# A change to a kernel

A Trainium2 kernel in raw Bass. Each change is traced through the code before it is run; then its result is given, and at the end why.

## The inputs

From the reference program:

~~~python
D_MODEL = 1024
BATCH = 1
SEQ = 1024
DEPTH = 1
DEC_BATCH = 8
DEC_SEQ = 4
PAST_LEN = 1024
PAGE_SIZE = 128
A_HEADS = 8
A_HD = 64
A_QK = 2 * A_HD
A_DV = 2 * A_HD
ROPE_THETA = 10000.0
Q_BLOCK = 128
B_HEADS = 8
B_DK = 128
B_DV = 128
CONV_W = 4
DN_CHUNK = 64
D_FF = 2816
NORM_EPS = 1e-6
A_Q_WIDTH = A_HEADS * A_QK
A_V_WIDTH = A_HEADS * A_DV
B_K_WIDTH = B_HEADS * B_DK
B_V_WIDTH = B_HEADS * B_DV
CONV_CH = 2 * B_K_WIDTH + B_V_WIDTH
IN_SPLITS = (A_Q_WIDTH, A_Q_WIDTH, A_V_WIDTH, CONV_CH, B_V_WIDTH, B_HEADS, B_HEADS, D_MODEL, D_MODEL)
D_IN = sum(IN_SPLITS)
kernel_name = "hybrid_diffattn_gdn_macaron_step"
~~~

The reference program's inputs, by name, type and shape:

~~~text
x_prompt: float32 [1, 1024, 1024]
x_sample: float32 [8, 4, 1024]
cache_k: float32 [1, 80, 128, 8, 128]
cache_v: float32 [1, 80, 128, 8, 128]
state_conv: float32 [1, 8, 3, 3072]
state_delta: float32 [1, 8, 8, 128, 128]
page_table: int32 [8, 8]
ffn1_pre_norm: float32 [1, 1024]
ffn1_w_in: float32 [1, 1024, 5632]
ffn1_w_out: float32 [1, 2816, 1024]
ffn1_post_norm: float32 [1, 1024]
mix_pre_norm: float32 [1, 1024]
w_in: float32 [1, 1024, 9232]
conv_w: float32 [1, 4, 3072]
lambda_q1: float32 [1, 64]
lambda_k1: float32 [1, 64]
lambda_q2: float32 [1, 64]
lambda_k2: float32 [1, 64]
attn_subln: float32 [1, 128]
a_log: float32 [1, 8]
dt_bias: float32 [1, 8]
delta_norm: float32 [1, 128]
w_a_out: float32 [1, 1024, 1024]
w_b_out: float32 [1, 1024, 1024]
w_o: float32 [1, 1024, 1024]
mix_post_norm: float32 [1, 1024]
ffn2_pre_norm: float32 [1, 1024]
ffn2_w_in: float32 [1, 1024, 5632]
ffn2_w_out: float32 [1, 2816, 1024]
ffn2_post_norm: float32 [1, 1024]
~~~

## The kernel

This version passes the check below. Parts that the changes do not touch are left out, as marked.

~~~python
from contextlib import ExitStack
import numpy as np
import concourse.bass as bass
from concourse import mybir
ALU = mybir.AluOpType
ACT = mybir.ActivationFunctionType
F32 = mybir.dt.float32
F32R = mybir.dt.float32r
I32 = mybir.dt.int32
AX = mybir.AxisListType
P = 128
D = 1024
KT = D // P
# ... lines 14 to 18 left out
CH = T // 3
# ... lines 20 to 46 left out
C_SAME = C_MNEW + NB * NS
C_EPS = C_SAME + NS
C_COS = C_EPS + 4
NCONST = C_COS
NROPE = 2 * T
def shape_constants():
# ... lines 53 to 74 left out
    c[:, C_EPS] = EPS
    c[:, C_EPS + 1] = 4.0 * EPS
# ... lines 77 to 108 left out
def attention_heads(nc, m, w_in, o_hi_dram, o_lo_dram, gates, k_prompt, v_prompt, k_sample, v_sample, cache_k, cache_v, page_table):
# ... lines 110 to 130 left out
        after = {6: (3, 4, 5, 6, 7), 3: (5, 6), 0: ()}[extra]
# ... lines 132 to 154 left out
    with ExitStack() as ctx:
        sem = semaphores(nc, ctx, "at_")
# ... lines 157 to 255 left out
        def _(act):
# ... lines 257 to 259 left out
            def take(h, par, g):
                u, c = divmod(g, 3)
                n, k, (kind, x) = unit_of(h, par, u)
                bank = bank_of(h, k, g)
                wait(act, proj_mm, 3 * n + c - 5)
                if kind in "qk":
# ... lines 266 to 271 left out
                    for q in range(4):
                        dst = rotx[32 * q:32 * q + 32, g % 2, :]
                        src = m.ps[32 * (q ^ 1):32 * (q ^ 1) + 32, bank, 0:CH]
                        ins = nc.scalar.mul(dst, src, HD ** -0.5 if kind == "q" else 1.0)
                        ins.then_inc(rot_done, 1)
                elif kind == "v":
                    if h is not None:
                        act.wait_ge(filled, NF * h + 6)
                    nc.scalar.copy(v_raw[:, cols(c)], m.ps[:, bank, 0:CH]).then_inc(v_raw_done, 1)
                else:
# ... lines 282 to 284 left out
                    nc.scalar.copy(gb[:, s, cols(c)], m.ps[:, bank, 0:CH]).then_inc(gate_taken, 1)
# ... lines 286 to 305 left out
            def head(h, par, more):
                fb, ab = NF * h + 6, NA * h + 3
                placed, tail = slots(h)
                def value(i):
# ... lines 310 to 317 left out
                    nc.scalar.activation(dst[:, i, :], m.ps[:, 6 + order[f] % 2, 0:P], ACT.Copy,
                                         scale=inv[:, i % 2, 0:1]).then_inc(moved_act, 1)
                    act.wait_ge(moved_act, ab + by_act[f] + 1)
                    nc.scalar.activation(o_sq[:, :], dst[:, i, :], ACT.Square, accum_out=sums[:, i:i + 1]).then_inc(scaled, 1)
                for i in range(TT + 1):
                    if i < TT:
                        for a in range(2):
# ... lines 325 to 329 left out
                            nc.scalar.activation(pr[:, i % 2, a, 0:(i + 1) * P],
                                                 m.ps[:, 2 + 2 * a:4 + 2 * a, :].rearrange("p b k -> p (b k)")[:, 0:(i + 1) * P],
                                                 ACT.Exp, bias=nmax[:, i % 2, a:a + 1],
# ... lines 333 to 338 left out
                if more:
                    rows(h + 1, 1 - par)
                    act.wait_ge(scaled, TT * h + TT)
                    nc.scalar.activation(o_ln[:, :], o_ss[:, 0, :], ACT.Ln, scale=1.0 / P, bias=m.cst[:, C_EPS:C_EPS + 1]).then_inc(out_ln, 1)
                    act.wait_ge(out_ln, h + 1)
                    nc.scalar.activation(o_rs[:, :], o_ln[:, :], ACT.Exp, scale=-0.5).then_inc(out_rstd, 1)
                if tail is not None:
                    take(h, par, tail)
                if more:
                    for n in range(2):
# ... lines 349 to 352 left out
                        nc.scalar.activation(o_hi[:, n * 512:(n + 1) * 512], m.ps[:, 6 + order[f] % 2, :], ACT.Copy,
                                             scale=subln[:, 0:1]).then_inc(out_hi, 1)
# ... lines 355 to 357 left out
        def _(dve):
            def rotate_odd(g):
# ... lines 360 to 364 left out
                nc.vector.tensor_tensor(qk[:, 0, u, cols(c)], rotx[:, 1, :], cosx[:, 1, :], ALU.add).then_inc(roped_odd, 1)
# ... lines 366 to 413 left out
            def head(h, par, more):
                fb, db = NF * h + 6, ND * h + 3
                placed, tail = slots(h)
                for i in range(TT + 1):
                    if i < TT:
                        for a in range(2):
# ... lines 420 to 422 left out
                            nc.vector.tensor_tensor(s[:, i * P:(i + 1) * P], s[:, i * P:(i + 1) * P], m.cst[:, C_CAUS:C_CAUS + P],
                                                    ALU.add).then_inc(masked, 1)
# ... lines 425 to 441 left out
                    if i < TT:
                        dve.wait_ge(exp_done, 2 * TT * h + 2 * i + 2)
                        wait(dve, scaled, TT * h + i - 1)
                        nc.vector.reciprocal(inv[:, i % 2, :], den[:, i % 2, :]).then_inc(inv_done, 1)
# ... lines 446 to 449 left out
                        nc.vector.scalar_tensor_tensor(out=pr[:, i % 2, 0, 0:(i + 1) * P], in0=pr[:, i % 2, 1, 0:(i + 1) * P],
                                                       scalar=ratio[:, i % 2:i % 2 + 1], in1=pr[:, i % 2, 0, 0:(i + 1) * P],
                                                       op0=ALU.mult, op1=ALU.add).then_inc(mixed, 1)
# ... lines 453 to 474 left out
        def _(pool):
# ... lines 476 to 479 left out
            def rotate(h, par, g):
# ... lines 481 to 489 left out
                nc.gpsimd.tensor_tensor(qk[:, par, u, cols(c)], rotx[:, g % 2, :], cosx[:, g % 2, :], ALU.add).then_inc(roped, 1)
# ... lines 491 to 532 left out
        def _(pe):
# ... lines 534 to 542 left out
            def group(h, par, g):
                u, c = divmod(g, 3)
                n, k, (kind, x) = unit_of(h, par, u)
                bank = bank_of(h, k, g)
# ... lines 547 to 559 left out
                for f in range(KT):
                    w = slice(f * P, (f + 1) * P)
                    for i, (a, b) in enumerate(((m.w_hi, m.p_hi), (m.w_hi, m.p_lo), (m.w_lo, m.p_hi))):
                        mm = nc.tensor.matmul(m.ps[:, bank, 0:CH], a[:, k, w], b[:, f, cols(c)],
# ... lines 564 to 660 left out
def attention_sample(nc, m, cache_k, cache_v, o_dram, w_in):
# ... lines 662 to 667 left out
    with ExitStack() as ctx:
        sem = semaphores(nc, ctx, "sa_", m.keys_in + m.vals_in + [m.last_gate, m.gates_in])
# ... lines 670 to 741 left out
        def _(act):
# ... lines 743 to 751 left out
            def exps(n):
                act.wait_ge(neg_max, n + 1)
                wait(act, combined, n - 1)
                nc.scalar.activation(pr[:, n % 2, 0:PAST], m.ps[:, 4:6, :].rearrange("p b k -> p (b k)"), ACT.Exp,
                                     bias=nmax[:, n % 2:n % 2 + 1], accum_out=den[:, 0:1]).then_inc(exp_done, 1)
                nc.scalar.activation(pr[:, n % 2, PAST:PAST + NS], sn[:, 0:NS], ACT.Exp, bias=nmax[:, n % 2:n % 2 + 1],
# ... lines 758 to 760 left out
            nc.scalar.activation(m.o_ss[:, 1, :], m.o_ss[:, 0, :], ACT.Ln, scale=1.0 / P, bias=m.cst[:, C_EPS:C_EPS + 1]).then_inc(head_ln, 1)
            act.wait_ge(head_ln, 1)
            nc.scalar.activation(m.o_ss[:, 2, :], m.o_ss[:, 1, :], ACT.Exp, scale=-0.5).then_inc(head_rs, 1)
# ... lines 764 to 788 left out
        def _(dve):
# ... lines 790 to 793 left out
            def maxima(n):
# ... lines 795 to 797 left out
                nc.vector.tensor_tensor(sn[:, 0:NS], m.ps[:, 7, 0:NS], m.cst[:, C_MNEW + b * NS:C_MNEW + (b + 1) * NS], ALU.add).then_inc(masked, 1)
# ... lines 799 to 807 left out
            def weights(n):
                dve.wait_ge(exp_done, 2 * n + 2)
                nc.vector.tensor_tensor(sn[:, NS + 1:NS + 2], den[:, 0:1], den[:, 1:2], ALU.add).then_inc(den_done, 1)
                dve.wait_ge(den_done, n + 1)
                nc.vector.reciprocal(inv[:, 0:1], sn[:, NS + 1:NS + 2]).then_inc(inv_done, 1)
# ... lines 813 to 952 left out
def delta_heads(nc, m, w_in, w_next, gc_dram, oa_hi_dram, oa_lo_dram, oa_dram, o_dram, state, conv_prompt, conv_sample, delta_prompt, delta_sample):
    with ExitStack() as ctx:
        sem = semaphores(nc, ctx, "dl_")
        s_sq, s_summed, s_log, s_scale, s_normed, s_gained, s_stored = (
            sem("row_" + n) for n in ("sq", "summed", "log", "scale", "normed", "gained", "stored"))
# ... lines 958 to 979 left out
        row_in, row_hi, row_lo, s_high, s_low = (sem("row_" + n) for n in ("in", "hi", "lo", "s_high", "s_low"))
# ... lines 981 to 1010 left out
        with ExitStack() as early:
            s_hi, s_lo = (early.enter_context(nc.sbuf_tensor("dl_rows_" + n, [P, H * NS], F32R)) for n in ("hi", "lo"))
# ... lines 1013 to 1136 left out
        def _(act):
# ... lines 1138 to 1140 left out
            def take(h, kind, c, weights=True):
                n, k = unit(h, kind)
                bank = (k + c) % 2
                act.wait_ge(proj_mm, 3 * n + c + 1)
                if last(h) and kind == "q":
# ... lines 1146 to 1149 left out
                    nc.scalar.copy(xc[:, 0, cols(c)], m.ps[:, bank, 0:CH]).then_inc(taken, 1)
                    nc.scalar.copy(m.p_hi[:, H - 1, cols(c)], xc[:, 1, cols(c)]).then_inc(row_hi, 1)
                elif last(h):
                    if kind == "z" and c == 0:
                        act.wait_ge(q_scaled, 2 * h + 2)
                    nc.scalar.copy(m.acc_early[:, {"z": KT - 1, "k": 0, "v": 1}[kind], cols(c)], m.ps[:, bank, 0:CH]).then_inc(taken, 1)
                elif kind == "z":
                    if c == 0:
                        wait(act, out_done, 16 * h)
                    nc.scalar.activation(zs[:, cols(c)], m.ps[:, bank, 0:CH], ACT.Silu).then_inc(taken, 1)
                else:
# ... lines 1161 to 1164 left out
                    if c < 2:
                        nc.scalar.copy(xc[:, u, 3 + c * CH:3 + (c + 1) * CH], m.ps[:, bank, 0:CH]).then_inc(taken, 1)
                    else:
                        nc.scalar.copy(xc[:, u, 3 + 2 * CH:3 + LP], m.ps[:, bank, 0:LP - 2 * CH])
                        nc.scalar.copy(sample_cols(xc[:, u, :])[:, :, 3:7],
                                       m.ps[:, bank, LP - 2 * CH:CH].rearrange("p (b l) -> p b l", l=LS)).then_inc(taken, 1)
# ... lines 1171 to 1177 left out
            def first():
# ... lines 1179 to 1182 left out
                nc.scalar.activation(g_lg, g_lg, ACT.Ln, bias=m.cst[0:H, C_ONE:C_ONE + 1]).then_inc(g_logged, 1)
                act.wait_ge(s_summed, 1)
                nc.scalar.activation(rows_log, m.ps[:, 5, 0:H * NS], ACT.Ln, scale=1.0 / P, bias=m.cst[:, C_EPS:C_EPS + 1]).then_inc(s_log, 1)
# ... lines 1186 to 1201 left out
                nc.scalar.activation(rows_scale, rows_log, ACT.Exp, scale=-0.5).then_inc(s_scale, 1)
# ... lines 1203 to 1208 left out
            def out_root(h):
                act.wait_ge(o_eps, h + 1)
                nc.scalar.activation(ssq[:, 3, :, 1], ssq[:, 3, :, 0], ACT.Sqrt, scale=1.0 / P).then_inc(o_root, 1)
            def head(h):
# ... lines 1213 to 1242 left out
                nc.scalar.activation(ssq[:, 1, :, 1], ssq[:, 0, :, 1], ACT.Sqrt, bias=m.cst[:, C_EPS:C_EPS + 1]).then_inc(rooted, 1)
# ... lines 1244 to 1328 left out
        def _(dve):
# ... lines 1330 to 1346 left out
            def product(x, u, i):
                wgt = m.convw[:, bass.ds(x + u * H, 1), :].rearrange("p o w -> p (o w)")
                dve.wait_ge(conv_done, 12 * x + 4 * u + i)
                nc.vector.scalar_tensor_tensor(out=cs[:, u, 0:CO], in0=xc[:, u, i:i + CO], scalar=wgt[:, i:i + 1], in1=cs[:, u, 0:CO],
                                               op0=ALU.mult, op1=ALU.add).then_inc(conv_done, 1)
# ... lines 1352 to 1359 left out
            def row_norm(x, h):
                a, b = 4 * x, 4 * x + PARTS[x][0]
                if x == 0:
                    dve.wait_ge(o_root, h + 1)
                    nc.vector.reciprocal(ssq[:, 3, :, 1], ssq[:, 3, :, 1]).then_inc(o_rs, 1)
# ... lines 1365 to 1374 left out
            def first():
# ... lines 1376 to 1381 left out
                nc.vector.tensor_scalar(g_x[0:H, :].rearrange("p (c t) -> p c t", c=3), m.ps[0:H, 2:5, 0:CH], m.alog[0:H, 1:2], None, ALU.add).then_inc(g_shifted, 1)
# ... lines 1383 to 1385 left out
                nc.vector.scalar_tensor_tensor(out=g_na, in0=g_x[0:H, :], scalar=0.0, in1=g_lg, op0=ALU.max, op1=ALU.add).then_inc(g_soft, 1)
# ... lines 1387 to 1422 left out
            def head(h):
                more = not last(h)
                inner = not (isinstance(h, int) and h == 0)
                def sums(x):
                    a, b = 4 * x, 4 * x + PARTS[x][0]
                    dve.wait_ge(squared, 3 * h + x + 1)
                    nc.vector.tensor_reduce(ssq[:, 0, a:b, :], sqs[:, a:b, :, :], AX.X, ALU.add).then_inc(sum_sq, 1)
                def scale_columns():
                    dve.wait_ge(sum_sq, 3 * h + 3)
                    nc.vector.tensor_scalar(sc[:, QE, :], ssq[:, 0, :, 0], EPS * P * P, EPS * EPS * P * P, ALU.mult, ALU.add)
                    dve.wait_ge(staged, h + 1)
                    dve.wait_ge(rooted, h + 1)
                    nc.vector.reciprocal(sc[:, RS, :], ssq[:, 1, :, 1]).then_inc(scales, 1)
# ... lines 1436 to 1543 left out
                for t in range(TT):
# ... lines 1545 to 1548 left out
                    else:
                        dve.wait_ge(s_done, TT * h + t)
                        dve.wait_ge(o_mm, TT * h + t + 1)
                        nc.vector.scalar_tensor_tensor(out=st[:, :], in0=st[:, :], scalar=col[:, K_EGT, t:t + 1],
                                                       in1=m.ps[:, 6, 0:P],
                                                       op0=ALU.mult, op1=ALU.add).then_inc(s_done, 1)
# ... lines 1555 to 1559 left out
                    if t in (3, 5):
# ... lines 1561 to 1563 left out
                        nc.vector.tensor_tensor(sts[:, 4 * g:4 * g + 4, :], sts[:, 4 * g:4 * g + 4, :], bank4(3 + 4 * g, 4, P), ALU.add).then_inc(s_done_s, 1)
# ... lines 1565 to 1585 left out
                nc.vector.tensor_tensor(ssq[:, 3, :, 0], ssq[:, 3, :, 0], sc[:, QE, :], ALU.add).then_inc(o_eps, 1)
# ... lines 1587 to 1657 left out
        def _(pe):
# ... lines 1659 to 1662 left out
            def piece(h, kind, c, i=0, of=1):
# ... lines 1664 to 1669 left out
                lo, hi = len(terms) * i // of, len(terms) * (i + 1) // of
                for j in range(lo, hi):
# ... lines 1672 to 1913 left out
def ffn_units(nc, m, sem, w_in, w_out, d_hid, first_hi, first_lo, x, t_val, t_hi, t_lo, pair_mem, hid_hi, hid_lo, gb, rstd, pre, spans, acc, staged):
# ... lines 1915 to 1929 left out
    e.y_squared, e.y_copied, e.y_pooled, e.y_summed, e.y_logged, e.y_rooted = (
        sem(n) for n in ("y_squared", "y_copied", "y_pooled", "y_summed", "y_logged", "y_rooted"))
    e.y_normed, e.h_resid = sem("y_normed"), sem("h_resid")
    win = w_in.rearrange("o (f p) n -> p (o f) n", p=P)
    wout = w_out.rearrange("o (t p) n -> p (o t) n", p=P)
    HALF = KT // 2
# ... lines 1936 to 1939 left out
    WIDE = max(hi - lo for lo, hi in spans)
# ... lines 1941 to 1975 left out
    def y_scaled(act):
        for f in range(HALF):
            nc.scalar.activation(t_val[:, N4, f, :], x_quarter(1, 1, f), ACT.Copy, scale=gain(1, f)).then_inc(e.y2, 1)
# ... lines 1979 to 1991 left out
    def t_high(act):
# ... lines 1993 to 1998 left out
        for f in range(HALF):
            act.wait_ge(e.d1, f + 1)
            nc.scalar.activation(t_hi[:, T1, f, :], t_val[:, T1, f, :], ACT.Copy, scale=gain(0, f)).then_inc(e.t_split, 1)
# ... lines 2002 to 2101 left out
    def load_hid(sp, n):
        c, k = divmod(n, FT)
        lo, hi = spans[c]
# ... lines 2105 to 2111 left out
        sp.dma_start(staged(c, n % 4)[:, 0:hi - lo], d_hid[k, :, lo:hi]).then_inc(e.hid_full[n % 4], 16)
    def hid_high(act, n):
        c, k = divmod(n, FT)
        lo, hi = spans[c]
# ... lines 2116 to 2120 left out
        nc.scalar.copy(hid_hi[:, k, 0:hi - lo], staged(c, n % 4)[:, 0:hi - lo]).then_inc(e.hid_hi, 1)
    def hid_low(dve, n):
        c, k = divmod(n, FT)
        lo, hi = spans[c]
        dve.wait_ge(e.hid_hi, n + 1)
        nc.vector.tensor_tensor(hid_lo[:, k, 0:hi - lo], staged(c, n % 4)[:, 0:hi - lo], hid_hi[:, k, 0:hi - lo].bitcast(F32),
# ... lines 2127 to 2167 left out
    def scalar(act, t_free, during):
# ... lines 2169 to 2174 left out
        for t in range(2, FT):
            s = 7 * (t - 2)
            bank = 2 * (t % 2)
# ... lines 2178 to 2182 left out
            nc.scalar.copy(tmp[:, 2, :].rearrange("p (b n) -> p b n", b=2), m.ps[:, bank:bank + 2, 0:HB]).then_inc(e.p1, 1)
# ... lines 2184 to 2212 left out
    def scaled(out, bank, c):
        return nc.vector.tensor_tensor(out[:, cols(c)], m.ps[:, bank, 0:CH], rstd[:, cols(c)], ALU.mult)
# ... lines 2215 to 2240 left out
    def vector(dve, scale_in, between, during):
# ... lines 2242 to 2255 left out
        for t in range(2, FT):
# ... lines 2257 to 2274 left out
            nc.vector.tensor_tensor(u2, b, two(tmp[:, 2, :]), ALU.add).then_inc(e.u2, 1)
# ... lines 2276 to 2279 left out
            nc.vector.tensor_tensor(u3, c, u2, ALU.add).then_inc(e.u3, 1)
# ... lines 2281 to 2284 left out
            nc.vector.tensor_tensor(up[1], d, u3, ALU.add).then_inc(e.up_sum, 1)
# ... lines 2286 to 2294 left out
            nc.vector.tensor_tensor(up[0], c, u2, ALU.add).then_inc(e.up_sum, 1)
# ... lines 2296 to 2300 left out
            nc.vector.tensor_tensor(g[1], d, u2, ALU.add).then_inc(e.gate_sum, 1)
# ... lines 2302 to 2323 left out
    def gpsimd(pool, x_dead):
        t_differences(pool)
        x_dead()
        for t in range(2, FT):
# ... lines 2328 to 2335 left out
            nc.gpsimd.tensor_tensor(s_buf[:, 0, :], r[:, 1, 0:512], r[:, 1, 512:1024], ALU.add).then_inc(e.s_made, 1)
# ... lines 2337 to 2343 left out
    def product(pe, t, i):
# ... lines 2345 to 2348 left out
        bank = (own, 2 - own, 4, 6, own, 4, 6)[i]
# ... lines 2350 to 2380 left out
        for n in range(2):
            for f in range(HALF):
# ... lines 2383 to 2391 left out
                for q, (lo, y) in enumerate(((False, y_hi), (False, y_lo), (True, y_hi))):
                    mm = nc.tensor.matmul(m.ps[:, bank + n, 0:HB], w_slot(s, lo)[:, w], y, start=(i < 4 and f == 0 and q == 0),
                                          stop=((i >= 4 or i == 1) and f == HALF - 1 and q == 2), skip_group_check=True)
        mm.then_inc(e.up_mm, 1)
    def out_step(pe, h, o, k):
        u = h * FT + k
        c = h // 2
        lo, hi = spans[c]
        bank = 4 * (h % 2) + o
        for n, (low_part, y) in enumerate(((False, hid_hi), (False, hid_lo), (True, hid_hi))):
            mm = nc.tensor.matmul(m.ps[:, bank, 0:hi - lo], unit_slot(u, low_part)[:, o * P:(o + 1) * P], y[:, k, 0:hi - lo],
# ... lines 2403 to 2445 left out
    def result(j):
        c, o = divmod(j, KT)
        lo, hi = spans[c]
        return m.ps[:, o, 0:hi - lo], acc[:, o, 0:hi - lo]
    def total(c):
        lo, hi = spans[c]
        return flat[:, 0:hi - lo]
    def ring(c, o):
        lo, hi = spans[c]
        k = 1 + (o - 1) % 4
        return flat[:, k * WIDE:k * WIDE + hi - lo]
    def square(act, j):
        c, o = divmod(j, KT)
        act.wait_ge(e.out_mm, output_done(j))
        if o == 0:
            wait(act, e.y_normed, KT * c)
        elif o <= 4:
            wait(act, e.y_pooled, 7 * c)
        else:
            act.wait_ge(e.y_pooled, 7 * c + o - 4)
        nc.scalar.activation(ring(c, o) if o else total(c), result(j)[0], ACT.Square).then_inc(e.y_squared, 1)
    def copy_out(dve, j):
        dve.wait_ge(e.y_squared, j + 1)
        e.acc_free(dve, j)
        nc.vector.tensor_copy(result(j)[1], result(j)[0]).then_inc(e.y_copied, 1)
    def sum_pool(pool, c):
        for o in range(1, 8 if c < 2 else 4):
            pool.wait_ge(e.y_squared, KT * c + o + 1)
            if o > 1:
                pool.wait_ge(e.y_pooled, 7 * c + o - 1)
            nc.gpsimd.tensor_tensor(total(c), total(c), ring(c, o), ALU.add).then_inc(e.y_pooled, 1)
    def sum_y(pe, c, bank):
        lo, hi = spans[c]
        mean = m.cst[:, C_MEAN:C_MEAN + P]
        if c < 2:
            pe.wait_ge(e.y_copied, KT * c + bank + 1)
            pe.wait_ge(e.y_pooled, 7 * c + 7)
            nc.tensor.matmul(m.ps[:, bank, 0:hi - lo], mean, total(c), start=True, stop=True).then_inc(e.y_summed, 1)
        else:
            pe.wait_ge(e.y_pooled, 17)
            nc.tensor.matmul(m.ps[:, bank, 0:hi - lo], mean, total(c), start=True, stop=False)
            for o in range(4, KT):
                pe.wait_ge(e.y_squared, KT * c + o + 1)
                mm = nc.tensor.matmul(m.ps[:, bank, 0:hi - lo], mean, ring(c, o), start=False, stop=(o == KT - 1))
            mm.then_inc(e.y_summed, 1)
# ... lines 2491 to 2502 stand in the diff
                                       op0=ALU.mult, op1=ALU.mult).then_inc(e.y_normed, 1)
    e.load_first, e.load_second, e.high, e.high_first, e.low, e.low_first, e.first_chunk = load_first, load_second, high, high_first, low, low_first, first_chunk
    e.y_scaled, e.t_values = y_scaled, t_values
    e.sum_pool, e.sum_y, e.root_y, e.norm = sum_pool, sum_y, root_y, norm
    e.sync, e.scalar, e.vector, e.gpsimd, e.tensor = sync, scalar, vector, gpsimd, tensor
    return e
def tokens_ffn(nc, m, keep, x_prompt, x_sample, gains, subln, dnorm, lams, a_log, dt_bias, state_conv, conv_w, w_in, w_out, d_resid, d_x, d_hid, w_next):
    with ExitStack() as ctx:
        sem = semaphores(nc, ctx, "f1_")
        place = lambda to, n, s, d=F32: to.enter_context(nc.sbuf_tensor("f1_" + n, s, d))
        ident_in, const_in, gain_in, lam_in, conv_in, alog_in = (
            sem(n) for n in ("ident_in", "const_in", "gain_in", "lam_in", "conv_in", "alog_in"))
        row_in = [sem(f"row_in{i}") for i in range(TT + 1)]
        gain_turned, conv_turned, lam_spread, turned, moved = (sem(n) for n in ("gain_turned", "conv_turned", "lam_spread", "turned", "moved"))
        gain_there, conv_there, lam_s, lam_e, lam_f, lam_there, alog_exp = (
            sem(n) for n in ("gain_there", "conv_there", "lam_s", "lam_e", "lam_f", "lam_there", "alog_exp"))
        x_hi, x_lo, squared, halved, summed, logged, rooted = (
            sem(n) for n in ("x_hi", "x_lo", "squared", "halved", "summed", "logged", "rooted"))
        h_squared, h_pooled, h_summed, h_logged, h_rooted, u_done, u_hi, u_lo, qk_mm = (
            sem(n) for n in ("h_squared", "h_pooled", "h_summed", "h_logged", "h_rooted", "u", "u_hi", "u_lo", "qk_mm"))
        spilled, next_in, next_hi, next_lo = sem("spilled"), [sem(f"next_in{n}") for n in range(3)], sem("next_hi"), sem("next_lo")
        x_spilled, res_in = sem("x_spilled"), sem("res_in")
        HALF = KT // 2
        NG, NR, CT = 6 * KT + 2, NB * (CW - 1), CONV_CH // P
        KIND = HALF * (T // 2)
        with ExitStack() as early:
            pair_mem = (place(early, "s", [P, 4, 512]), place(early, "ex_hi", [P, 2, 512], F32R), place(early, "ex_lo", [P, 2, 512], F32R),
                        place(early, "raw_odd", [P, 2, D]), place(early, "tmp", [P, 3, T // 2]))
        with ExitStack() as early:
            place(early, "s_again", [P, 4, 512])
            acc, res, u_ring = place(early, "acc", [P, KT, CH]), place(early, "res", [P, KT, CH]), place(early, "u_ring", [P, 2, CH])
        m.resid = place(ctx, "resid", [P, KT, T])
# ... lines 2535 to 2562 left out
        e = ffn_units(nc, m, sem, w_in, w_out, d_hid, m.w_hi, m.w_lo, m.resid, t_val, t_hi, t_lo, pair_mem, hid_hi, hid_lo, gb[:, :, :], rstd, 0,
                      [(c * CH, (c + 1) * CH) for c in range(3)], acc, staged)
# ... lines 2565 to 2571 left out
        def _(sp):
# ... lines 2573 to 2597 left out
            sp.dma_start(d_x, m.resid[:, :, :]).then_inc(x_spilled, 16)
            def res_load(c):
# ... lines 2600 to 2604 left out
                sp.dma_start(res[:, :, :], d_x[:, :, cols(c)]).then_inc(res_in, 16)
            def res_spill(c):
                sp.wait_ge(e.h_resid, 2 * c + 2)
                sp.dma_start(d_resid[:, :, cols(c)], res[:, :, :]).then_inc(spilled, 16)
# ... lines 2609 to 2626 left out
        def _(act):
# ... lines 2628 to 2637 left out
            def split(c):
                act.wait_ge(gain_there, 1)
                act.wait_ge(moved, tiles_of(c))
                for f in range(KT):
                    nc.scalar.activation(m.p_hi[:, f, cols(c)], m.resid[:, f, cols(c)], ACT.Copy, scale=m.gain[:, f:f + 1]).then_inc(x_hi, 1)
            def square(c):
                for a in range(2):
                    nc.scalar.activation(squares(c, a), m.resid[:, HALF * a:HALF * (a + 1), cols(c)], ACT.Square).then_inc(squared, 1)
            def log(c):
                act.wait_ge(summed, c + 1)
                nc.scalar.activation(rstd[:, cols(c)], m.ps[:, 6 + (c + 1) % 2, 0:CH], ACT.Ln, scale=1.0, bias=m.cst[:, C_EPS:C_EPS + 1]).then_inc(logged, 1)
            def root(c):
                act.wait_ge(logged, c + 1)
                nc.scalar.activation(rstd[:, cols(c)], rstd[:, cols(c)], ACT.Exp, scale=-0.5).then_inc(rooted, 1)
# ... lines 2652 to 2672 left out
            def h_square(c):
                for a in range(2):
                    act.wait_ge(e.h_resid, 2 * c + a + 1)
                    f = slice(HALF * a, HALF * (a + 1))
                    nc.scalar.activation(acc[:, f, :], res[:, f, :], ACT.Square).then_inc(h_squared, 1)
            def h_root(c):
                act.wait_ge(h_summed, c + 1)
                nc.scalar.activation(h_total, m.ps[:, 5, 0:CH], ACT.Ln, scale=1.0, bias=m.cst[:, C_EPS:C_EPS + 1]).then_inc(h_logged, 1)
                act.wait_ge(h_logged, c + 1)
                nc.scalar.activation(h_total, h_total, ACT.Exp, scale=-0.5).then_inc(h_rooted, 1)
# ... lines 2683 to 2685 left out
            def high_last_u(a):
                act.wait_ge(u_done, KT * 2 + HALF * (a + 1))
                f = slice(HALF * a, HALF * (a + 1))
                nc.scalar.copy(m.p_hi[:, f, cols(2)], acc[:, f, :]).then_inc(u_hi, 1)
# ... lines 2690 to 2722 left out
        def _(dve):
            def move(i):
# ... lines 2725 to 2727 left out
                nc.vector.tensor_copy(m.resid[:, :, i * P:i * P + n],
                                      m.ps[:, k:k + 2, :].rearrange("p b (f t) -> p (b f) t", t=P)[:, :, 0:n]).then_inc(moved, 1)
            def split(c):
                for f in range(KT):
                    dve.wait_ge(x_hi, KT * c + f + 1)
                    nc.vector.scalar_tensor_tensor(out=m.p_lo[:, f, cols(c)], in0=m.resid[:, f, cols(c)], scalar=m.gain[:, f:f + 1],
# ... lines 2734 to 2738 left out
            nc.vector.tensor_reduce(lrow[0:1, 6, 0:2], lrow[0:1, 4:6, :], AX.X, ALU.add).then_inc(lam_s, 1)
# ... lines 2740 to 2742 left out
            nc.vector.scalar_tensor_tensor(out=lrow[0:1, 7, 2:3], in0=lrow[0:1, 7, 0:1], scalar=LAM_INIT,
                                           in1=lrow[0:1, 7, 1:2], op0=ALU.add, op1=ALU.subtract).then_inc(lam_f, 1)
# ... lines 2745 to 2769 left out
            nc.vector.scalar_tensor_tensor(out=m.comb[:, :], in0=m.cst[:, C_MINUS:C_MINUS + 16], scalar=m.lam[:, 1:2],
                                           in1=m.cst[:, C_POS:C_POS + 16], op0=ALU.mult, op1=ALU.add).then_inc(lam_there, 1)
# ... lines 2772 to 2774 left out
            def resid(c, a):
                dve.wait_ge(e.y_normed, KT * c + HALF * (a + 1))
                dve.wait_ge(res_in, 16 * (c + 1))
                f = slice(HALF * a, HALF * (a + 1))
                nc.vector.tensor_tensor(res[:, f, :], res[:, f, :], acc[:, f, :], ALU.add).then_inc(e.h_resid, 1)
            def scale_u(c, f):
                dve.wait_ge(h_rooted, c + 1)
                wait(dve, u_lo, KT * c + f - 1)
                nc.vector.scalar_tensor_tensor(out=u_ring[:, f % 2, :], in0=res[:, f, :], scalar=m.gain[:, PRE + f:PRE + f + 1],
# ... lines 2784 to 2787 left out
            def scale_last_u(f):
                if f == 0:
                    dve.wait_ge(h_rooted, 3)
                nc.vector.scalar_tensor_tensor(out=acc[:, f, :], in0=res[:, f, :], scalar=m.gain[:, PRE + f:PRE + f + 1],
                                               in1=h_total, op0=ALU.mult, op1=ALU.mult).then_inc(u_done, 1)
            def low_last_u(a):
                dve.wait_ge(u_hi, 2 * KT + a + 1)
                f = slice(HALF * a, HALF * (a + 1))
                nc.vector.tensor_tensor(m.p_lo[:, f, cols(2)], acc[:, f, :], m.p_hi[:, f, cols(2)].bitcast(F32), ALU.subtract).then_inc(u_lo, 1)
            def low_next(n):
                dve.wait_ge(next_hi, n + 1)
                dst, hi = (next_w_lo[:, n, :], next_w_hi[:, n, :]) if n < 2 else (m.w_lo[:, 0, :], m.w_hi[:, 0, :])
                src = m.plain[:, n // 2, :, 2 * CH + n % 2 * P:2 * CH + n % 2 * P + P]
                nc.vector.tensor_tensor(dst.rearrange("p (f n) -> p f n", n=P), src, hi.bitcast(F32).rearrange("p (f n) -> p f n", n=P),
                                        ALU.subtract).then_inc(next_lo, 1)
            def during(h, k):
                c = h // 2 - 1
                if h in (2, 4):
# ... lines 2806 to 2808 left out
                    elif k in (12, 13):
                        resid(c, k - 12)
# ... lines 2811 to 2826 left out
            for a in range(2):
                for f in range(HALF * a, HALF * (a + 1)):
                    e.norm(dve, 2, f, POST)
                resid(2, a)
# ... lines 2831 to 2836 left out
        def _(pool):
            for c in range(3):
                pool.wait_ge(squared, 2 * c + 2)
                nc.gpsimd.tensor_tensor(squares(c, 0), squares(c, 0), squares(c, 1), ALU.add).then_inc(halved, 1)
# ... lines 2841 to 2843 left out
            def h_pool(c):
                pair = HALF // 2
                for a in range(2):
                    f = HALF * a
                    pool.wait_ge(h_squared, 2 * c + a + 1)
                    nc.gpsimd.tensor_tensor(acc[:, f:f + pair, :], acc[:, f:f + pair, :], acc[:, f + pair:f + HALF, :], ALU.add).then_inc(h_pooled, 1)
                pool.wait_ge(h_pooled, 3 * c + 2)
                nc.gpsimd.tensor_tensor(acc[:, 0:pair, :], acc[:, 0:pair, :], acc[:, HALF:HALF + pair, :], ALU.add).then_inc(h_pooled, 1)
# ... lines 2852 to 2857 left out
        def _(pe):
# ... lines 2859 to 2911 left out
            def sum_h(c):
                pe.wait_ge(h_pooled, 3 * c + 3)
                pe.wait_ge(e.y_copied, KT * c + 6)
                for f in range(2):
                    mm = nc.tensor.matmul(m.ps[:, 5, 0:CH], m.cst[:, C_MEAN:C_MEAN + P], acc[:, f, :], start=(f == 0), stop=(f == 1))
                mm.then_inc(h_summed, 1)
            def sum_last_h(a):
                pe.wait_ge(h_squared, 4 + a + 1)
                for f in range(HALF * a, HALF * (a + 1)):
                    mm = nc.tensor.matmul(m.ps[:, 5, 0:CH], m.cst[:, C_MEAN:C_MEAN + P], acc[:, f, :], start=(f == 0), stop=(f == KT - 1))
# ... lines 2922 to 2938 left out
                    elif k == 18:
                        sum_h(h // 2 - 1)
            def bank_free(h, o):
                if h in (3, 5) and o == 0:
                    pe.wait_ge(e.y_logged, (h - 1) // 2)
                elif h in (3, 5) and o == 1:
                    pe.wait_ge(h_logged, (h - 1) // 2)
            e.tensor(pe, during, bank_free)
            pe.wait_ge(e.y_copied, 20)
            e.sum_y(pe, 2, 2)
            pe.wait_ge(e.y_copied, 24)
            next_unit(0, 0)
            next_unit(0, 1)
            sum_last_h(0)
            next_unit(1, 0)
            sum_last_h(1)
            next_unit(1, 1)
            pe.wait_ge(e.y_logged, 3)
            next_unit(2, 0)
            pe.wait_ge(h_logged, 3)
            next_unit(2, 1)
def outputs_ffn(nc, m, keep, w_a, w_b, w_o, gates, ob_dram, d_resid, d_hid, w_in, w_out, y_prompt, y_sample):
    with ExitStack() as ctx:
        sem = semaphores(nc, ctx, "op_", [m.last_states])
        place = lambda to, n, s, d=F32: to.enter_context(nc.sbuf_tensor("op_" + n, s, d))
        raw_full, gate_in = [sem("raw_in0"), sem("raw_in1")], [sem("gate_in0"), sem("gate_in1")]
        BUFS = 4
        ob_in = [sem(f"ob_in{k}") for k in range(BUFS)]
        hi_done, lo_done, prod, taken, moved, opened, scaled = (sem(n) for n in ("o_hi", "o_lo", "prod", "taken", "moved", "opened", "scaled"))
        ob_hi, ob_lo, merged_hi, merged_lo = (sem(n) for n in ("ob_hi", "ob_lo", "merged_hi", "merged_lo"))
        squared, pooled, summed, logged, rooted = (sem(n) for n in ("squared", "pooled", "summed", "logged", "rooted"))
        normed, added, x_hi, x_lo = (sem(n) for n in ("normed", "added", "x_hi", "x_lo"))
# ... lines 2971 to 2976 stand in the diff
        SPANS = [(0, 3 * P), (3 * P, 6 * P), (6 * P, T)]
        with ExitStack() as early:
            q_hi, q_lo = place(early, "q_hi", [P, KT, T], F32R), place(early, "q_lo", [P, KT, T], F32R)
        with ExitStack() as early:
            first_hi, first_lo = place(early, "first_hi", [P, 2, D], F32R), place(early, "first_lo", [P, 2, D], F32R)
            sq_mid, sq_last = place(early, "sq_mid", [P, 2, HALF, CH]), place(early, "sq_last", [P, HALF, CH])
            place(early, "sq_gap", [P, 4 * KIND - 4 * D - 3 * HALF * CH])
            stage, sq_first, sq_last_half = place(early, "stage", [P, 3, HALF, CH]), place(early, "sq_first", [P, 2, HALF, CH]), place(early, "sq_last_half", [P, HALF, CH])
        with ExitStack() as early:
            place(early, "t_hi_again", [P, 4 * KIND])
            t_val = place(early, "t_val", [P, 4, HALF, T // 2])
        with ExitStack() as early:
            hid_hi, hid_lo = place(early, "hid_hi", [P, FT, 3 * P], F32R), place(early, "hid_lo", [P, FT, 3 * P], F32R)
        t_hi, t_lo = place(ctx, "t_hi", [P, 4, HALF, T // 2], F32R), place(ctx, "t_lo", [P, 4, HALF, T // 2], F32R)
        gb = place(ctx, "gb", [P, 2, T])
        pair_mem, acc = m.pair_mem, m.acc_chunk
        def h_squares(c, a):
            if c == 2:
                return (sq_last, sq_last_half)[a][:, :, :]
            return (sq_first, sq_mid)[c][:, a, :, :]
        other_half = m.plain[:, 0, :, :].rearrange("p f t -> p (f t)")
        res = other_half[:, HALF * T:HALF * T + KT * 3 * P].rearrange("p (f t) -> p f t", f=KT)
        def staged_hid(c, k):
            return m.plain[:, 0, k, 0:3 * P] if c == 0 else m.plain[:, 0, k, T - 3 * P:T]
        sums, sq_even = gb[:, 0, :], gb[:, 1, :]
        spare = m.cst[:, C_TRI:C_TRI + T]
        e = ffn_units(nc, m, sem, w_in, w_out, d_hid, first_hi, first_lo, m.acc, t_val, t_hi, t_lo, pair_mem, hid_hi, hid_lo, gb[:, :, :], spare, 4 * KT,
                      SPANS, acc, staged_hid)
        block = ctx.enter_context(nc.Block())
        yp = y_prompt.rearrange("o (t p) d -> (o t) p d", p=P)
        ident = m.cst[:, C_ID:C_ID + P]
        lows = m.plain[:, 1, :, :].rearrange("p f t -> p (f t)")
# ... lines 3009 to 3020 left out
        def staged(j):
            return m.fin_rows[:, :, :].rearrange("p t d -> p (t d)")[:, 0:T] if j == KT - 1 else m.acc[:, DONE + (j if j < BUFS else j - 3), :]
# ... lines 3023 to 3029 left out
        def _(sp):
# ... lines 3031 to 3046 left out
            def spill(c):
                sp.wait_ge(added, 2 * c + 2)
                sp.dma_start(d_resid[:, :, cols(c)], m.acc[:, :, cols(c)]).then_inc(spilled, 16)
# ... lines 3050 to 3078 left out
            def res_load(c):
                lo, hi = SPANS[c]
                if c == 0:
                    sp.wait_ge(e.y_copied, 1)
                else:
                    sp.wait_ge(e.h_resid, 2 * c)
                sp.dma_start(res[:, :, 0:hi - lo], d_resid[:, :, lo:hi]).then_inc(res_in, 16)
# ... lines 3086 to 3104 left out
        def _(act):
# ... lines 3106 to 3114 left out
            def merge(f):
                act.wait_ge(taken, 3 * (KT + f) + 3)
                nc.scalar.copy(m.p_hi[:, f, :], m.acc[:, f, :]).then_inc(merged_hi, 1)
            def empty(n, c):
                act.wait_ge(prod, made(n, c))
                act.wait_ge(merged_lo, n - 2 * KT + 1)
                nc.scalar.copy(m.acc[:, n % KT, cols(c)], m.ps[:, 3 * (n % 2) + c, 0:CH]).then_inc(moved, 1)
            def square(n):
# ... lines 3123 to 3125 left out
                nc.scalar.activation(sums if n == 2 * KT else sq_even, m.acc[:, n % KT, :], ACT.Square).then_inc(squared, 1)
            def square_last(n, c):
                act.wait_ge(moved, made(n, c) - MOVED)
                act.wait_ge(pooled, 5)
                nc.scalar.activation((sq_even if n == A else spare)[:, cols(c)], m.acc[:, n % KT, cols(c)], ACT.Square).then_inc(squared, 1)
            def root(k):
                act.wait_ge(summed, k + 1)
                dst = (sums if k < 3 else spare)[:, cols(k % 3)]
                nc.scalar.activation(dst, m.ps[:, 6 + k % 2, 0:CH], ACT.Ln, scale=1.0, bias=m.cst[:, C_EPS:C_EPS + 1]).then_inc(logged, 1)
                act.wait_ge(logged, k + 1)
                nc.scalar.activation(dst, dst, ACT.Exp, scale=-0.5).then_inc(rooted, 1)
            def split(c, f):
                act.wait_ge(added, 2 * c + f // HALF + 1)
                nc.scalar.activation(m.p_hi[:, f, cols(c)], m.acc[:, f, cols(c)], ACT.Copy, scale=m.gain[:, PRE + f:PRE + f + 1]).then_inc(x_hi, 1)
            def h_square(c):
                for a in range(2):
                    nc.scalar.activation(h_squares(c, a), m.acc[:, HALF * a:HALF * (a + 1), cols(c)], ACT.Square).then_inc(h_squared, 1)
            nc.scalar.activation(m.fin_ssq[:, 3, :, 1], m.fin_ssq[:, 3, :, 0], ACT.Sqrt, scale=1.0 / P).then_inc(fin_root, 1)
# ... lines 3144 to 3227 left out
        def _(dve):
# ... lines 3229 to 3236 left out
            def merge(f):
                dve.wait_ge(merged_hi, f + 1)
                nc.vector.tensor_tensor(m.p_lo[:, f, :], m.acc[:, f, :], m.p_hi[:, f, :].bitcast(F32), ALU.subtract).then_inc(merged_lo, 1)
# ... lines 3240 to 3245 left out
            nc.vector.reciprocal(m.fin_ssq[:, 3, :, 1], m.fin_ssq[:, 3, :, 1]).then_inc(fin_scale, 1)
            dve.wait_ge(fin_scale, 1)
            nc.vector.tensor_tensor(m.fin_rows[:, :, :], m.fin_rows[:, :, :], m.fin_ssq[:, 3, :, 1:2].to_broadcast([P, TT + 1, P]), ALU.mult).then_inc(fin_normed, 1)
            def open_done(n):
                dve.wait_ge(opened, n + 1)
                dst = m.acc[:, row_of_unit(n), :]
# ... lines 3252 to 3261 left out
            for n in range(DONE, A):
# ... lines 3263 to 3272 left out
                for c in range(3):
                    bank = m.ps[:, 3 * (n % 2) + c, 0:CH]
                    dst = m.acc[:, row_of_unit(n), cols(c)]
# ... lines 3276 to 3279 left out
                    if n < KT:
                        nc.vector.tensor_tensor(dst, bank, g, ALU.mult).then_inc(taken, 1)
                    elif n < 2 * KT:
                        nc.vector.tensor_tensor(g, bank, g, ALU.mult).then_inc(scaled, 1)
                        dve.wait_ge(scaled, 3 * (n - KT) + c + 1)
                        nc.vector.tensor_tensor(dst, dst, g, ALU.add).then_inc(taken, 1)
                low(n + 2)
            def norm(c):
                dve.wait_ge(rooted, c + 1)
                for f in range(KT):
                    x = m.acc[:, f, cols(c)]
                    nc.vector.scalar_tensor_tensor(out=x, in0=x, scalar=m.gain[:, POST + f:POST + f + 1], in1=sums[:, cols(c)],
                                                   op0=ALU.mult, op1=ALU.mult).then_inc(normed, 1)
                for a in range(2):
# ... lines 3294 to 3296 left out
                    x = m.acc[:, HALF * a:HALF * (a + 1), cols(c)]
                    nc.vector.tensor_tensor(x, x, stage[:, j % 3, :, :], ALU.add).then_inc(added, 1)
            def split(c):
                for f in range(KT):
                    dve.wait_ge(x_hi, KT * c + f + 1)
                    nc.vector.scalar_tensor_tensor(out=m.p_lo[:, f, cols(c)], in0=m.acc[:, f, cols(c)], scalar=m.gain[:, PRE + f:PRE + f + 1],
                                                   in1=m.p_hi[:, f, cols(c)].bitcast(F32), op0=ALU.mult, op1=ALU.subtract).then_inc(x_lo, 1)
            e.low_first(0)
            norm(0)
            e.low_first(1)
            split(0)
            norm(1)
            split(1)
            norm(2)
            e.low(2, 0)
            split(2)
            e.low(3, 1)
            def rooted_chunk(c):
                e.t_values(dve, c)
                dve.wait_ge(rooted, 3 + c + 1)
            def resid(c, a):
                lo, hi = SPANS[c]
                dve.wait_ge(e.y_normed, KT * c + HALF * (a + 1))
                dve.wait_ge(res_in, 16 * (c + 1))
                f = slice(HALF * a, HALF * (a + 1))
                x = acc[:, f, 0:hi - lo]
                nc.vector.tensor_tensor(x, x, res[:, f, 0:hi - lo], ALU.add).then_inc(e.h_resid, 1)
            def during(h, k):
                c = h // 2 - 1
                if h in (2, 4):
                    if 8 <= k < 12:
                        e.norm(dve, c, 2 * (k - 8), 5 * KT)
                        e.norm(dve, c, 2 * (k - 8) + 1, 5 * KT)
                    elif k in (12, 13):
                        resid(c, k - 12)
            def acc_free(dve, j):
                if j % KT == 0:
                    wait(dve, turned, 3 * (j // KT))
            e.acc_free = acc_free
            e.vector(dve, rooted_chunk, lambda: e.t_values(dve, HALF - 1), during)
# ... lines 3337 to 3343 stand in the diff
        @block.gpsimd
        def _(pool):
            def halve(c):
                pool.wait_ge(h_squared, 2 * c + 2)
                nc.gpsimd.tensor_tensor(h_squares(c, 0), h_squares(c, 0), h_squares(c, 1), ALU.add).then_inc(halved, 1)
            for n in range(2 * KT + 1, A):
                pool.wait_ge(squared, n - 2 * KT + 1)
                if n > 2 * KT + 1:
                    pool.wait_ge(pooled, n - 2 * KT - 1)
                nc.gpsimd.tensor_tensor(sums, sums, sq_even, ALU.add).then_inc(pooled, 1)
            for c in range(3):
                pool.wait_ge(squared, 6 + 2 * c + 1)
                pool.wait_ge(pooled, 5)
                nc.gpsimd.tensor_tensor(sums[:, cols(c)], sums[:, cols(c)], sq_even[:, cols(c)], ALU.add).then_inc(pooled, 1)
            halve(1)
            halve(2)
            pool.wait_ge(summed, 4)
# ... lines 3361 to 3366 stand in the diff
                k = n % 2
                xh, xl = (q_hi, q_lo) if n // KT == 1 else (m.p_hi, m.p_lo)
                if n in (2 * KT, 2 * KT + 1):
                    pe.wait_ge(taken, 3 * (n - 2) + c + 1)
                elif n >= 2 * KT:
                    pe.wait_ge(moved, made(n - 2, c) - MOVED)
                elif n >= DONE + 2:
                    pe.wait_ge(taken, 3 * (n - 2) + c + 1)
                for f in range(KT):
                    if n == 2 * KT and c == 0:
                        pe.wait_ge(merged_lo, f + 1)
                    for j, (a, x) in enumerate(((m.w_hi, xh), (m.w_hi, xl), (m.w_lo, xh))):
                        mm = nc.tensor.matmul(m.ps[:, 3 * k + c, 0:CH], a[:, k, f * P:(f + 1) * P], x[:, f, cols(c)],
                                              start=(f == 0 and j == 0), stop=(f == KT - 1 and j == 2))
                mm.then_inc(prod, 1)
            def sum_post(c):
                pe.wait_ge(pooled, 5 + c + 1)
                pe.wait_ge(squared, 6 + 2 * c + 2)
                wait(pe, logged, c - 1)
                mean = m.cst[:, C_MEAN:C_MEAN + P]
                nc.tensor.matmul(m.ps[:, 6 + c % 2, 0:CH], mean, sums[:, cols(c)], start=True, stop=False)
                nc.tensor.matmul(m.ps[:, 6 + c % 2, 0:CH], mean, spare[:, cols(c)], start=False, stop=True).then_inc(summed, 1)
            def sum_pre(c):
                pe.wait_ge(logged, c + 2)
                if c == 0:
                    pe.wait_ge(h_squared, 2)
                else:
                    pe.wait_ge(halved, c)
                n = KT if c == 0 else HALF
                for f in range(n):
                    mm = nc.tensor.matmul(m.ps[:, 6 + (c + 1) % 2, 0:CH], m.cst[:, C_MEAN:C_MEAN + P], h_squares(c, f // HALF)[:, f % HALF, :],
                                          start=(f == 0), stop=(f == n - 1))
# ... lines 3399 to 3439 left out
            def turn_half(i, a):
                c = min(i // 3, 2)
                lo = i * P - SPANS[c][0]
                n = P if i < TT else NS
                for f in range(HALF):
                    mm = nc.tensor.transpose(m.ps[0:n, pair(i) + a, f * P:(f + 1) * P], acc[:, HALF * a + f, lo:lo + n], ident)
                return mm
            def turn(i):
                if i % 3 == 0:
                    pe.wait_ge(e.h_resid, 2 * (i // 3) + 2)
                    pe.wait_ge(e.y_copied, KT * (i // 3) + KT)
                elif i % 3 == 1:
                    pe.wait_ge(e.y_logged, i // 3 + 1)
                else:
                    pe.wait_ge(row_act, i - 1)
                turn_half(i, 0)
                turn_half(i, 1).then_inc(turned, 1)
            def during(h, k):
                if h in (2, 4):
                    c = h // 2 - 1
                    if k == 5:
                        e.sum_y(pe, c, 4)
                    elif k == 17:
                        turn(3 * c)
                    elif k == 18:
                        turn(3 * c + 1)
                    elif k == 21:
                        turn(3 * c + 2)
            def bank_free(h, o):
                if h in (3, 5):
                    pe.wait_ge(row_act, 3 * ((h - 1) // 2) - (1 if o < 2 else 0))
            e.tensor(pe, during, bank_free)
            pe.wait_ge(e.y_copied, 20)
# ... lines 3473 to 3479 stand in the diff
                        mm.then_inc(turned, 1)
def program(nc, io):
    with ExitStack() as ctx:
        def sb(name, shape, dt=F32, to=ctx):
            return to.enter_context(nc.sbuf_tensor(name, shape, dt))
        m = Memory()
        m.d_const, m.d_rope = io["c_const"], io["c_rope"]
        d_resid = nc.dram_tensor("d_resid", (P, KT, T), F32, kind="Internal").ap()
        d_x = nc.dram_tensor("d_x", (P, KT, T), F32, kind="Internal").ap()
        d_hid = nc.dram_tensor("d_hid", (FT, P, T), F32, kind="Internal").ap()
        d_gates = nc.dram_tensor("d_gates", (2 * KT, P, T), F32, kind="Internal").ap()
        d_oa = nc.dram_tensor("d_oa", (P, T), F32, kind="Internal").ap()
        d_oa_hi = nc.dram_tensor("d_oa_hi", (H, P, T), F32, kind="Internal").ap()
        d_oa_lo = nc.dram_tensor("d_oa_lo", (H, P, T), F32, kind="Internal").ap()
        d_gc = nc.dram_tensor("d_gc", (H, T), F32, kind="Internal").ap()
        d_ob = nc.dram_tensor("d_ob", (H, P, T), F32, kind="Internal").ap()
        m.cst = sb("cst", [P, NCONST])
        m.gain = sb("gain", [P, 6 * KT + 2])
        m.cst8 = sb("conv_state", [P, CONV_CH // P, NB * (CW - 1)])
        m.convw = sb("conv_weight", [P, CONV_CH // P, CW])
        m.alog = sb("alog", [H, 4])
        m.lam = sb("lam", [P, 2])
        m.comb = sb("comb", [P, 16])
        with ExitStack() as early:
            m.plain = sb("plain", [P, 2, KT, T], to=early)
        m.p_hi = sb("p_hi", [P, KT, T], F32R)
        m.p_lo = sb("p_lo", [P, KT, T], F32R)
        m.w_raw = sb("w_raw", [P, 2, D])
        with ExitStack() as early:
            m.second = sb("second", [P, NPAGE, H // 2 * P], to=early)
        m.w_hi = sb("w_hi", [P, 2, D], F32R)
        m.w_lo = sb("w_lo", [P, 2, D], F32R)
        m.ps = ctx.enter_context(nc.psum_tensor("ps", [P, 8, 512], F32))
# ... lines 3513 to 3555 left out
        m.acc = m.acc_early
# ... lines 3557 to 3582 left out
~~~

## The check

Each version is built for the chip and then run in the instruction-level simulator with its race detector on. The run must end, and the outputs must be finite and agree with the reference within bounds. A version can fail by a data race, a semaphore race, a deadlock, NaN or inf, wrong values, a read of memory that it has not written, or a refusal by the build. The simulator fills memory that was never written with NaN and refuses most reads of bytes that still belong to an earlier tile.

## Change 1, to the kernel above

~~~diff
--- before.py
+++ after.py
@@ -2491,12 +2491,18 @@
     def root_y(act, c, bank):
         lo, hi = spans[c]
         act.wait_ge(e.y_summed, c + 1)
+        if c == 2:
+            nc.scalar.activation(total(c), m.ps[:, bank, 0:hi - lo], ACT.Sqrt, scale=4.0, bias=m.cst[:, C_EPS + 1:C_EPS + 2]).then_inc(e.y_logged, 1)
+            return
         nc.scalar.activation(total(c), m.ps[:, bank, 0:hi - lo], ACT.Ln, scale=4.0, bias=m.cst[:, C_EPS + 1:C_EPS + 2]).then_inc(e.y_logged, 1)
         act.wait_ge(e.y_logged, c + 1)
         nc.scalar.activation(total(c), total(c), ACT.Exp, scale=-0.5).then_inc(e.y_rooted, 1)
     def norm(dve, c, f, post):
         y = result(KT * c + f)[1]
         if f == 0:
+            if c == 2:
+                dve.wait_ge(e.y_logged, c + 1)
+                nc.vector.reciprocal(total(c), total(c)).then_inc(e.y_rooted, 1)
             dve.wait_ge(e.y_rooted, c + 1)
             dve.wait_ge(e.y_copied, KT * c + KT)
         nc.vector.scalar_tensor_tensor(out=y, in0=y, scalar=m.gain[:, post + f:post + f + 1], in1=total(c),
@@ -2971,6 +2977,7 @@
         h_squared, halved, spilled, res_in = (sem(n) for n in ("h_squared", "halved", "spilled", "res_in"))
         turned, row_act, row_dve, stored = (sem(n) for n in ("turned", "row_act", "row_dve", "stored"))
         stage_in = [sem(f"stage_in{k}") for k in range(3)]
+        last_resid = sem("last_resid")
         fin_root, fin_scale, fin_normed, fin_turned, fin_gated = (sem("fin_" + n) for n in ("root", "scale", "normed", "turned", "gated"))
         HALF = KT // 2
         KIND = HALF * (T // 2)
@@ -3337,7 +3344,7 @@
             for a in range(2):
                 for f in range(HALF * a, HALF * (a + 1)):
                     e.norm(dve, 2, f, 5 * KT)
-                resid(2, a)
+            resid(2, 1)
             dst, src = row_out(7)
             dve.wait_ge(turned, 8)
             nc.vector.tensor_copy(dst, src).then_inc(row_dve, 1)
@@ -3361,6 +3368,11 @@
             e.gpsimd(pool, lambda: pool.wait_ge(spilled, 48))
             for c in range(3):
                 e.sum_pool(pool, c)
+            lo, hi = SPANS[2]
+            pool.wait_ge(e.y_normed, KT * 2 + HALF)
+            pool.wait_ge(res_in, 48)
+            x = acc[:, 0:HALF, 0:hi - lo]
+            nc.gpsimd.tensor_tensor(x, x, res[:, 0:HALF, 0:hi - lo], ALU.add).then_inc(last_resid, 1)
         @block.tensor
         def _(pe):
             def unit(n, c):
@@ -3473,7 +3485,10 @@
             e.sum_y(pe, 2, 0)
             pe.wait_ge(e.y_copied, 24)
             for a in range(2):
-                pe.wait_ge(e.h_resid, 5 + a)
+                if a == 0:
+                    pe.wait_ge(last_resid, 1)
+                else:
+                    pe.wait_ge(e.h_resid, 5)
                 for i in range(6, TT + 1):
                     mm = turn_half(i, a)
                     if a == 1:
~~~

### Trace

**Step 1. Hunks in order.**
- `root_y`: for `c == 2` one `Sqrt` writes `total(2)` and increments `y_logged`; the `Ln`, the wait and the `Exp` are skipped. Both callers of `ffn_units` get this.
- `norm`: for `c == 2, f == 0` DVE waits `y_logged >= 3`, takes `reciprocal` of `total(2)` in place, and increments `y_rooted`.
- `outputs_ffn`: a new semaphore `last_resid`.
- DVE tail: `resid(2, a)` in the loop becomes one `resid(2, 1)` after it.
- Pool tail: after the `sum_pool` calls, an add on `acc[:, 0:4, 0:288]` and `res[:, 0:4, 0:288]`, incrementing `last_resid`.
- PE tail: half 0 waits `last_resid >= 1`, half 1 waits `h_resid >= 5`.

Sizes: T is 1024 + 32 = 1056, CH is 352, `SPANS[2]` is (768, 1056), width 288.

**Step 2. Is the value the same?** The old pair gave exp(-0.5 · ln(4x + 4·eps)). The new pair gives 1/sqrt(4x + 4·eps), with the same `scale=4.0` and the same bias column `C_EPS + 1`. These agree mathematically. The Trainium skill's ScalarE page gives sqrt a loose generation budget but a measured maximum of 58 ULP on [1,2), against 165 for exp. No accuracy loss of consequence follows. `Sqrt` is already used in this kernel, for instance for `o_root`. The result is an ordinary fp32 SBUF tensor, and `reciprocal` on DVE is the recommended form.

**Step 3. Order around `total(2)`.** PE's `sum_y` for c = 2 reads `total(2)` and then increments `y_summed`. ACT does `act.wait_ge(e.y_summed, c + 1)`, that is 3, before overwriting it, so the write comes after those reads. DVE waits `y_logged >= 3` before the reciprocal reads the bytes. `dve.wait_ge(e.y_rooted, c + 1)` follows, also 3, so the `scalar_tensor_tensor` does not read a stale reciprocal on its own engine. That wait matters, since the DVE drain alone does not make a same-engine read after write safe; it is kept.

**Step 4. `y_rooted` now has two incrementing engines. Can a wait be met by the wrong one?** Increments 1 and 2 come from ACT's `Exp` for c = 0 and 1; increment 3 comes from DVE. DVE calls `e.norm(dve, c, 0, ...)` for c = 0 and 1 inside `during`, waiting 1 and 2, before the tail reaches c = 2. Both ACT increments have therefore been seen by DVE before its own. No wait can be met by a different set of increments.

The count is also complete: `norm(dve, 2, 0, ...)` occurs once in the printed tail of each FFN, giving 3 in total. In `tokens_ffn` the c = 0 and 1 calls fall in omitted lines 2803-2826. The needed waits on them are inside `norm` itself, for any call with f = 0.

**Step 5. Does someone depend on the dropped `Exp`?** Printed waits on `y_logged` are `bank_free` with (h - 1)//2, so 1 and 2; `turn` with i//3 + 1, so 1 and 2; and PE's final 3 before `next_unit(2, 0)`. The last one protects the PSUM bank of `sum_y(pe, 2, 2)`, and `Sqrt` is now the sole ACT reader there; its increment comes on completion. The ACT lines after `root_y` in both tails are omitted, so nothing is claimed of them.

**Step 6. Counts of `h_resid` in `outputs_ffn`.** c = 0 gives 2, c = 1 gives 4, c = 2 now gives 5. Waits: `res_load(1)` at 2, `res_load(2)` at 4, `turn(0)` at 2, `turn(3)` at 4, and the tail at 5. All are reachable. Could 5 be reached before half 1 is finished? The fifth increment is exactly `resid(2, 1)`, which waits `y_normed >= 16 + 8 = 24` and `res_in >= 48`. The old 6 would now hang; it was changed to 5 in the PE hunk. `tokens_ffn` keeps its own `resid` in the loop, so its sixth increment remains for `h_square`.

**Step 7. The Pool add.** `acc`, `res`, `res_in`, `SPANS` and `e` are names of the enclosing function, while `lo, hi, x` are local to the Pool body. All operands are SBUF, so the bar on GpSimd touching PSUM is not reached. Both inputs have shape [128, 4, 288], as the output has.

Is `acc[:, 0:4]` complete? `y_normed >= 20` means 8 + 8 + 4 increments, so f = 0..3 of c = 2 are normed. Those norms each followed `y_copied >= 24`. Is `res` loaded? `res_in >= 48` requires all three loads. `res_load(2)` is issued after `h_resid >= 4`, whose adds had waited `res_in` 32; the loads thus cannot mix their partial increments.

Does DVE touch the same bytes at that time? Its norms f = 4..7 and `resid(2, 1)` use `acc` rows 4..7 and `res` rows 4..7. Rows 0..3 are disjoint from these, and the shared read of `total(2)` is not a Pool access.

**Step 8. PE's half 0.** It reads `acc[:, 0..3]` after `last_resid >= 1`, so after the Pool result. It writes PSUM `pair(i)` for i = 6..8. The old wait on `h_resid` 5 also carried DVE history: earlier bank reads by DVE, and ACT's read of bank 0 of `sum_y(pe, 2, 0)`. Is that lost? Pool's `y_normed` wait carries DVE through norm f = 3 of c = 2, which includes `y_copied` 24 and the new `dve.wait_ge(e.y_logged, c + 1)`. The `Sqrt` read of bank 0 is therefore ordered before the transposes. PE also waits `y_copied >= 24` itself.

Half 1 comes later on the same PE queue and waits on DVE directly. The later row copies wait `turned` (8 for row 7), which comes after half 1 and so after both residual adds. A row destination over `acc` or `res` could not precede Pool's reads by that path. `row_out` itself is omitted.

**Step 9. A cycle?** Pool finishes `sum_pool(2)` (17 increments of `y_pooled`) before its new waits. PE needs 17 for `sum_y(2)`, then ACT does `Sqrt`, DVE the reciprocal and norms to 20, Pool adds, and PE transposes half 0. DVE reaches `resid(2, 1)` without Pool's add or PE's half 0. DVE waits `turned >= 8` only afterwards. The chain has no back edge. One more semaphore is small against the 256 on the core, of which some are reserved; the omitted allocation shows no total.

**Step 10. Weighing.** No fault was found. The riskiest new access is the Pool add on `acc[:, 0:4]` beside DVE's norms, closed by `pool.wait_ge(e.y_normed, KT * 2 + HALF)` ahead of it and `pe.wait_ge(last_resid, 1)` behind it. The mixed incrementers of `y_rooted` are closed by DVE's earlier waits. What remains open is in omitted lines: another wait on `h_resid` 6, or an ACT use of the skipped `Exp`. The forecast is a pass.

Verdict before the run: it passes the check (chance of passing: 87 in 100).

### Result

The version passed the check. It also gave the right result on a Trainium2 chip.

## Why change 1 passed

A near version deadlocked:

~~~text
DeadlockException: Deadlock detected!
simulate(): machine quiescent with 17 timeline(s) still parked — deadlock:
  core 0 I-28132: parked on SemWait { wait: SyncWait { sync_type: semaphore, id: 184, ant_name: Some("op_out_lo"), wait_mode: sem_ge_imm, wait_value: Some(49), wait_reg: None }, receive_overhead_ns: 0 }
  core 0 I-29571: parked on SemWait { wait: SyncWait { sync_type: semaphore, id: 194, ant_name: Some("op_y_pooled"), wait_mode: sem_ge_imm, wait_value: Some(1), wait_reg: None }, receive_overhead_ns: 8 }
[cut]
~~~

From that version to this one:

~~~diff
--- before.py
+++ after.py
@@ -3367,4 +3367,6 @@
             pool.wait_ge(summed, 4)
             e.gpsimd(pool, lambda: pool.wait_ge(spilled, 48))
+            for c in range(3):
+                e.sum_pool(pool, c)
             lo, hi = SPANS[2]
             pool.wait_ge(e.y_normed, KT * 2 + HALF)
@@ -3372,6 +3374,4 @@
             x = acc[:, 0:HALF, 0:hi - lo]
             nc.gpsimd.tensor_tensor(x, x, res[:, 0:HALF, 0:hi - lo], ALU.add).then_inc(last_resid, 1)
-            for c in range(3):
-                e.sum_pool(pool, c)
         @block.tensor
         def _(pe):
~~~

The riskiest place is the Pool tail. The added work waits for `e.y_normed` at `KT * 2 + HALF` = 20, that is 8 + 8 + 4 norms, and Pool takes its instructions in order. Those norms depend on Pool: `sum_y` waits for `e.y_pooled`, `root_y` waits for `y_summed`, and `norm` waits for `y_rooted`. The code's rule is that Pool must issue every `e.sum_pool(pool, c)` before it waits for norms those sums feed. Here the loop stands first; its 7 + 7 + 3 = 17 increments do not need the residual add that Pool now does.

The near version put the loop after that wait, so `y_pooled` could not leave 0. The message shows `op_y_pooled` awaited at 1. Likely this is ACT in `square`, where `act.wait_ge(e.y_pooled, 7 * c + o - 4)` gives 1 at c = 0, o = 5. The cut message names no engine, and the tie of the `op_out_lo` wait is not printed.

The data side also holds. Pool's add covers `acc` and `res` rows 0 to 3, DVE's `resid(2, 1)` rows 4 to 7. `pe.wait_ge(last_resid, 1)` orders half 0 of the transposes, and `h_resid` at 5 is the count that `resid(2, 1)` completes.

The trace in hindsight. Step 9 decided it: Pool finishes its 17 increments before its new waits. Steps 6 to 8 support it with recounted thresholds 5, 20, 24 and 48, which are right.

Step 5 is false in "Printed waits on `y_logged` are `bank_free`... `turn`... and PE's final 3": `root_y` also prints `act.wait_ge(e.y_logged, c + 1)`, and `norm` the new DVE wait, which step 3 has. Step 4 is false in "omitted lines 2803-2826": part of that range is printed, including `resid(c, k - 12)`.

Steps 4, 5, 8 and 9 leaned on left-out lines. The pass settles the doubts about another `h_resid` wait, a later use of the skipped `Exp` and space; the chip run gave right values too.

To carry over. When work is moved to an in-order engine's tail behind a wait on a later stage's result, check that the same engine has already issued everything that stage needs, and recount the semaphore the moved work used to raise.
